# A change to a kernel

A Trainium2 kernel in raw Bass. Each change is traced through the code before it is run; then its result is given, and at the end why.

## The inputs

From the reference program:

~~~python
D_MODEL = 1024
BATCH = 1
SEQ = 256
DEPTH = 1
N_MIXERS = 3
N_LAYERS_A = len(range(0, DEPTH, N_MIXERS))
N_LAYERS_B = len(range(1, DEPTH, N_MIXERS))
N_LAYERS_C = len(range(2, DEPTH, N_MIXERS))
DEEPNORM_ALPHA = (2.0 * DEPTH) ** 0.25
DEEPNORM_BETA = (8.0 * DEPTH) ** -0.25
LN_EPS = 1e-5
A_HEADS = 8
A_HEAD_DIM = D_MODEL // A_HEADS
MOBA_BLOCK = 256
MOBA_TOPK = 3
MOBA_Q_CHUNK = 16
REL_BUCKETS = 32
REL_MAX_DIST = 128
B_GROUPS = 8
B_WIDTH = 2 * D_MODEL
B_CHUNK = 128
C_HEADS = 4
C_KEY_DIM = D_MODEL // 2
C_VAL_DIM = D_MODEL
C_DK = C_KEY_DIM // C_HEADS
C_DV = C_VAL_DIM // C_HEADS
C_GATE_RANK = 16
C_GATE_NORMALIZER = 16.0
C_CHUNK = 64
C_IN_WIDTH = 2 * C_KEY_DIM + 2 * C_VAL_DIM + C_GATE_RANK
N_EXPERTS = 32
TOP_K = 4
D_EXPERT = D_MODEL
SWIGLU_LIMIT = 7.0
SWIGLU_ALPHA = 1.702
MOE_ROW_BLOCK = 128
MIX_WIDTH = D_MODEL
HGRN_WIDTH = MIX_WIDTH // 2
HGRN_HEADS = 4
HGRN_HEAD_DIM = HGRN_WIDTH // HGRN_HEADS
CONV_WIDTH = MIX_WIDTH - HGRN_WIDTH
CONV_K = 3
def setup_inputs(seed=0):
    out = dict(first_inputs(seed))
    for name, value in second_inputs(seed + 1).items():
        if name != "x":
            out[name + "_2"] = value
    return out
def setup_inputs(seed=0):
    import zlib
    import numpy as np
    out = dict(_drawn_inputs(seed))
    spreads = {}
    factors = {'moe_b_gate_up': 8.0, 'moe_b_down': 7.851, 'hgrn_norm_g_2': 2.713}
    for name, (base, spread) in spreads.items():
        noise = np.random.default_rng([zlib.crc32(name.encode()), seed]).standard_normal(out[name].shape)
        drawn = base * np.exp(spread * noise) if base else spread * noise
        out[name] = __import__('jax').numpy.asarray(drawn.astype(out[name].dtype))
    for name, factor in factors.items():
        out[name] = (out[name] * factor).astype(out[name].dtype)
    return out
~~~

## The kernel

This version passes the check below. Parts that the changes do not touch are left out, as marked.

~~~python
from contextlib import ExitStack
import numpy as np
import concourse.bass as bass
from concourse import mybir
P = 128
T, D = 256, 1024
NT = T // P
KC = D // P
H = 8
N_EXP, TOPK, FE = 32, 4, 1024
CAP = 64
EXTRA = T * TOPK // (CAP + 1)
EXTRA_AFTER = 8
RESIDUAL_AT = 24
HG = 4
CB = 4
FF = 2816
FB = FF // P
UPG = FB // 2
LEVELS = (1, 2, 4, 8, 16, 32, 64)
ALPHA = 2.0 ** 0.25
LN_EPS, RMS_EPS = 1e-5, 1e-6
# ... lines 23 to 25 left out
SLOT = 4096
SLOTS = 9
PIECES_E = 6
SPLIT_X, SCRATCH, W2_FIRST, SPLIT_FIRST, SPLIT_LAST = 0, 1, 3, 6, 8
W2_PLACES = 6
SPLITS = 3
IN_PIECES = 14
PAIRS = H // 2
IN_PARTS = 3 * PAIRS
HALF = SLOT // 2
# ... lines 36 to 39 left out
UP, DOWN, PIECES = IN2 + IN_PIECES, IN2 + IN_PIECES + FB, IN2 + IN_PIECES + FB + FB // 2
# ... lines 41 to 78 left out
def build(nc, x, xT, rel_bias, a_w_in, a_w_out, ln_g, ln_b, w_router, b_router, w_gu, b_gu, w_down, b_down,
# ... lines 80 to 83 left out
    with ExitStack() as ctx:
        def sb(name, shape, start, dt=f32):
            return nc.alloc_sbuf_tensor_at(name, shape, dt, offset=SBUF_BASE + 4 * start)
        def sem(name):
            return ctx.enter_context(nc.semaphore(name))
        f32r = mybir.dt.float32r
        ring = sb("ring", [P, SLOTS * SLOT], 0)
        x_hi, x_lo = (sb(n, [P, KC, T], SPLIT_X * SLOT + j * KC * T, f32r) for j, n in enumerate(("x_hi", "x_lo")))
        w_hi, w_lo = (sb(n, [P, SPLITS, HALF], SPLIT_FIRST * SLOT + j * SPLITS * HALF, f32r)
                      for j, n in enumerate(("w_hi", "w_lo")))
        arena = sb("arena", [P, 13720], SLOTS * SLOT)
        cst = sb("cst", [P, CONSTS], SLOTS * SLOT + 13720)
        vrow_a = sb("vrow_a", [P, P], SLOTS * SLOT + 13720 + CONSTS)
        vrow_b = sb("vrow_b", [36, P], SLOTS * SLOT + 13720 + CONSTS + P)
        vcol = sb("vcol", [P, 164], SLOTS * SLOT + 13720 + CONSTS + 2 * P)
        bank = [ctx.enter_context(nc.psum_tensor(f"bank{b}", [P, 512], f32)) for b in range(8)]
        def const(name, rows=P):
            return cst[0:rows, _C[name][0]:_C[name][1]]
        def at(start, *dims, rows=P):
            size = int(np.prod(dims))
            v = arena[0:rows, start:start + size]
            if len(dims) == 2:
                v = v.rearrange("p (a b) -> p a b", a=dims[0])
            if len(dims) == 3:
                v = v.rearrange("p (a b c) -> p a b c", a=dims[0], b=dims[1])
            return v
        def slot(s, a):
# ... lines 111 to 116 stand in the diff
        qT = at(2048, H, T)
        kT = at(4096, H, T)
        v_tok = at(6144, NT, D)
        bias = at(8192, H, T)
        prob = at(11264, 2, 3 * P)
        probT = at(12032, 2, 3 * P)
        OUT_BANKS = (4, 6, 5, 0)
        o_hi, o_lo = (sb(n, [P, H, T], SLOTS * SLOT + start, f32r) for n, start in (("o_hi", 2048), ("o_lo", 4096)))
# ... lines 125 to 133 left out
        row_g = at(8192, D)
        row_b = at(9216, D)
# ... lines 136 to 176 left out
        x2 = at(0, NT, D)
# ... lines 178 to 188 left out
        ss2 = at(11300, 16)
        sq_sum = at(11316, 16)
        post_g = at(11340, D)
        post_b = at(12364, D)
        def scratch(start, *dims):
            start += SCRATCH * SLOT
            v = ring[:, start:start + int(np.prod(dims))]
            return v.rearrange("p (a b) -> p a b", a=dims[0]) if len(dims) == 2 else v
        zl = scratch(0, HG, T)
        kl = scratch(1024, HG, T)
        ql = scratch(2048, HG, T)
        o_tok = scratch(0, NT, 512)
        att = scratch(3072, 8, P)
        att2 = scratch(4096, HG, P)
        lev = scratch(4608, 1 + len(LEVELS), P)
# ... lines 204 to 214 stand in the diff
        attn_w = [sem(f"attn_w{s}") for s in range(8)]
        a_out_in = [sem(f"a_out_in{s}") for s in range(2)]
        hi_ready, lo_ready, piece_used = sem("hi_ready"), sem("lo_ready"), sem("piece_used")
        first_hi, first_lo = sem("first_hi"), sem("first_lo")
        a_hi_ready, a_lo_ready = sem("a_hi_ready"), sem("a_lo_ready")
        ring_in = [sem(f"ring_in{s}") for s in range(SLOTS)]
# ... lines 221 to 250 left out
        var_ready, rough_ready = sem("var_ready"), sem("rough_ready")
# ... lines 252 to 258 left out
        gb_ready, gc_ready, ch_read, conv_ready = sem("gb_ready"), sem("gc_ready"), sem("ch_read"), sem("conv_ready")
        dec_ready, z_ready, ql_ready = sem("dec_ready"), sem("z_ready"), sem("ql_ready")
        lv_ps, lv_ready, o2_ps, o2_sq, o2_ready = (sem("lv_ps"), sem("lv_ready"), sem("o2_ps"), sem("o2_sq"),
                                                   sem("o2_ready"))
        mT_ps, mT_ready, mix_ps, mix_sq, x3_ready = (sem("mT_ps"), sem("mT_ready"), sem("mix_ps"), sem("mix_sq"),
# ... lines 264 to 270 stand in the diff
        EXTRA_ACT = dict(xe=1, xeT=2, sig=3, actT=4, selgT=5, y=6)
        EXTRA_PE = dict(xe=1, xeT=2, gate_up=6, actT=7, selgT=8, down=10, done=11)
        EXTRA_FROM = 2
        def step_of(steps, k, name):
            return k * max(steps.values()) + steps[name]
        def extra_item(k):
            return k * EXTRA_PE["done"] + EXTRA_FROM
# ... lines 278 to 286 left out
        def w2_place(pos, size=HALF):
            start = W2_FIRST * SLOT + pos % W2_PLACES * HALF
            return ring[:, start:start + size]
# ... lines 290 to 332 left out
        def _(sp):
            for j in range(2):
                part = slice(j * HALF // 2, (j + 1) * HALF // 2)
                sp.dma_start(at(0, 2 * D)[:, part], xT[:, part]).then_inc(xb_in if j else xa_in, 16)
                sp.dma_start(a_place(0)[:, part], a_w_in[0, :, part]).then_inc(attn_w[0] if j else first_in, 16)
            for p in range(1, 8):
                sp.dma_start(a_place(p), a_w_in[p, :, :]).then_inc(attn_w[p % 8], 16)
                if p == 1:
                    sp.dma_start(cst[:, :], consts[:, :]).then_inc(rest_in, 16)
            sp.wait_ge(xT_lo, 2)
            sp.dma_start(x_tok, x.rearrange("(t p) d -> p t d", p=P)).then_inc(x_in, 16)
            for p in range(8, IN_PARTS):
                sp.wait_ge(lo_ready, max(p - 7, p - A_PLACES + 1))
                sp.dma_start(a_place(p), a_w_in[p, :, :]).then_inc(attn_w[p % 8], 16)
            def a_free(s):
                return min(2 * (s - A_FIRST) + 2, IN_PARTS) if s != A_FIRST else IN_PARTS
            for g in range(2):
                sp.wait_ge(lo_ready, a_free(A_OUT[g]))
                sp.dma_start(slot(A_OUT[g], 4), a_w_out[g * 512:(g + 1) * 512, :].rearrange("(c p) n -> p c n", p=P)
                             ).then_inc(a_out_in[g], 16)
            def load_piece(n):
                src, row0, a = expert_piece(n % PIECES_E)
                sp.dma_start(slot(n % SLOTS, a),
                             src[n // PIECES_E, row0:row0 + a * P, :].rearrange("(p c) n -> p c n", p=P)
                             ).then_inc(ring_in[n % SLOTS], 16)
            for n in (4, 5, A_FIRST):
                sp.wait_ge(lo_ready, a_free(n))
                load_piece(n)
            for g in range(2):
                sp.wait_ge(lo_ready, OUT1 + 2 * g + 2)
                load_piece(A_OUT[g])
            sp.wait_ge(out_ps, NT)
# ... lines 365 to 368 left out
            for n in range(SLOTS, first_late):
                sp.wait_ge(piece_done, n - SLOTS + 1)
                load_piece(n)
            sp.wait_ge(items_ready, 1)
            n_extra = sp.value_load(item_exp[0:1, EXTRA:EXTRA + 1], min_val=0, max_val=EXTRA)
            with sp.Fori(0, EXTRA) as i:
                with sp.If(i < n_extra):
                    e = sp.value_load(item_exp[0:1, bass.ds(i, 1)], min_val=0, max_val=N_EXP - 1)
                    sp.wait_ge(extra_pe, extra_item(i))
                    for s in range(PIECES_E):
                        src, row0, a = expert_piece(s)
                        sp.dma_start(slot((first_late + s) % SLOTS, a),
                                     src[bass.ds(e, 1), row0:row0 + a * P, :].rearrange("o (p c) n -> p (o c) n", p=P)
                                     ).then_inc(extra_in, 16)
            sp.wait_ge(extra_pe, extra_item(n_extra) - 1)
            for n in range(first_late, N_EXP * PIECES_E):
                sp.wait_ge(piece_done, n - SLOTS + 1)
                load_piece(n)
            def wait_used(pos):
                if pos < 0:
                    sp.wait_ge(piece_done, place_free(W2_FIRST + pos % W2_PLACES // 2))
                elif pos < OUT2_POS:
                    sp.wait_ge(lo_ready, IN2 + pos + 1)
                elif pos < UP_POS:
                    sp.wait_ge(mix_ps, 3 + (pos - OUT2_POS) // 2)
                else:
                    sp.wait_ge(lo_ready, UP + pos - UP_POS + 1)
            for pos, dst, src in w2_loads:
                if OUT2_POS <= pos < UP_POS:
                    wait_used(pos + 1 - W2_PLACES)
# ... lines 399 to 408 stand in the diff
            pool.dma_start(behind_sb, behind[:, :]).then_inc(rel_in, 16)
            pool.dma_start(relb_sb, rel_bias[:, :]).then_inc(rel_in, 16)
            fc = ffn_conv.rearrange("j (f p) -> (j f) p", p=P)
            pool.dma_start(vrow_a[:, :], fc[0:P, :]).then_inc(vrow_in, 16)
            pool.dma_start(vrow_b[0:4, :], fc[P:132, :]).then_inc(vrow_in, 16)
# ... lines 414 to 424 left out
            pool.dma_start(row_g, row(ln_g[0, :], D)).then_inc(ln0_in, 16)
            pool.dma_start(row_b, row(ln_b[0, :], D)).then_inc(ln0_in, 16)
# ... lines 427 to 437 left out
            pool.dma_start(row_g, row(ln_g[1, :], D)).then_inc(ln1_in, 16)
            pool.dma_start(row_b, row(ln_b[1, :], D)).then_inc(ln1_in, 16)
            pool.wait_ge(moe_done, NT)
            pool.dma_start(lev, levels[:, :, :]).then_inc(lev_in, 16)
            pool.wait_ge(x2_ready, NT)
# ... lines 443 to 454 stand in the diff
            def turn(dst, src, rows=P):
                return pe.transpose(dst, src, ident[0:rows, 0:rows])
            def product(p, dst, tokens_stationary=False, fresh=0):
                pe.wait_ge(*((first_lo, 1) if p == 0 else (lo_ready, p + 1)))
                hi, lo = (v[:, p % SPLITS, :].rearrange("p (c n) -> p c n", c=KC) for v in (w_hi, w_lo))
                for j in range(2):
                    part = slice(j * P, (j + 1) * P)
                    for c in range(KC):
                        if p == 0 and j == 0 and c == KC // 2:
                            pe.wait_ge(xT_lo, 2)
                            pe.wait_ge(lo_ready, 1)
                        if fresh and j == 0:
                            pe.wait_ge(hT_hi, fresh * KC - KC + c + 1)
                            pe.wait_ge(hT_lo, fresh * KC - KC + c + 1)
                        for n, (w, a) in enumerate(((hi, x_hi), (hi, x_lo), (lo, x_hi))):
                            lhs, rhs = (a[:, c, part], w[:, c, :]) if tokens_stationary else (w[:, c, part], a[:, c, :])
                            last = mm(dst[:, j * T:(j + 1) * T], lhs, rhs, start=c == 0 and n == 0,
                                      stop=c == KC - 1 and n == 2)
# ... lines 473 to 503 left out
            for r in range(IN_PARTS):
                j, part = r // 3, r % 3
                if r >= 3:
                    pe.wait_ge(*((proj_dve, j) if part == 1 else (proj_act, 2 * j - (part == 0))))
                for half, last in enumerate(product(IN1 + r, bank[4 + part], part == 2)):
                    if half:
                        last.then_inc(proj_ps, 1)
                    elif r == 0:
                        pe.wait_ge(rel_in, 48)
                        mm(bank[7][0:H, :], relb_sb, bucket_sb, start=True, stop=True).then_inc(rel_ps, 1)
# ... lines 514 to 542 left out
            def out_part(q, t):
                pe.wait_ge(lo_ready, OUT1 + q + 1)
                for h in (2 * q, 2 * q + 1):
                    hi, lo = (like(v, OUT1 + q)[:, h % 2, :] for v in (w_hi, w_lo))
                    a_hi, a_lo = (v[:, h, t * P:(t + 1) * P] for v in (o_hi, o_lo))
                    for g in range(2):
                        cols = slice(g * 512, (g + 1) * 512)
# ... lines 550 to 592 left out
            mm(bank[0][:, N_EXP:2 * N_EXP], before, chosen[:, 1, :], start=False, stop=True).then_inc(rank_ps, 1)
# ... lines 594 to 647 left out
            for i in range(N_EXP):
# ... lines 649 to 653 left out
                for s in range(4):
                    n = PIECES_E * i + s
                    pe.wait_ge(ring_in[n % SLOTS], 16 * (n // SLOTS + 1))
                    gate_up(s, slot(n % SLOTS, 2)).then_inc(piece_done, 1)
# ... lines 658 to 692 left out
                for s in range(2):
                    n = PIECES_E * i + 4 + s
                    pe.wait_ge(ring_in[n % SLOTS], 16 * (n // SLOTS + 1))
                    down_e(s, slot(n % SLOTS, 4)).then_inc(piece_done, 1)
                if i == 0:
# ... lines 698 to 700 left out
                    mm(bank[4][:, 3:4], const("incl", N_EXP), blocks, start=True, stop=True).then_inc(span_ps, 1)
                if pause:
# ... lines 703 to 708 left out
                    with pe.Fori(0, EXTRA) as k:
                        with pe.If(k < n_extra):
# ... lines 711 to 718 left out
                            for s in range(4):
                                gate_up(s, slot((PIECES_E * (EXTRA_AFTER + 1) + s) % SLOTS, 2)).then_inc(extra_pe, 1)
# ... lines 721 to 746 left out
            def turn_tokens(src, ready, ps):
# ... lines 748 to 750 left out
                pe.wait_ge(*ready(0))
# ... lines 752 to 754 left out
                pe.wait_ge(*ready(1))
                for b in range(4):
                    half(b, 0, 1)
                    half(b, 1, 1).then_inc(ps, 1)
            turn_tokens(xn, lambda t: (xn_ready, t + 1), hT_ps)
            for r in range(8):
                if r < 4:
                    pe.wait_ge(hT_lo, min(KC, 2 * r + 2))
# ... lines 763 to 780 left out
            done = 0
# ... lines 782 to 805 left out
            def mix(t, g, chunks):
                w = w2_place(OUT2_POS + 2 * g, SLOT).rearrange("p (c n) -> p c n", c=KC)
                for c in chunks:
                    lhs = mixT[:, c, t * P:(t + 1) * P] if c < HG else gb[:, c - HG, t * P:(t + 1) * P]
                    last = mm(bank[2 + 2 * t + g][:, :], lhs, w[:, c, :], start=c == HG, stop=c == HG - 1)
                return last
            pe.wait_ge(conv_ready, CB)
            for g in range(2):
                pe.wait_ge(w2_in[(OUT2_POS + 2 * g) % W2_PLACES], w2_count[OUT2_POS + 2 * g])
                for t in range(NT):
                    mix(t, g, range(HG, KC))
# ... lines 817 to 821 left out
                        last = turn(bank[6 + g][:, j * T + t * P:j * T + (t + 1) * P],
                                    o_tok[:, t, h * P:(h + 1) * P])
                last.then_inc(mT_ps, 1)
            pe.wait_ge(mT_ready, 4)
            for t in range(NT):
# ... lines 827 to 833 stand in the diff
                if f >= 2:
                    pe.wait_ge(up_ready, f - 1)
# ... lines 836 to 864 stand in the diff
            copy = nc.scalar.copy
            activate = nc.scalar.activation
            log_exp = "natural_log_exp_and_others"
            nc.scalar.preload_act_table_set(log_exp)
# ... lines 869 to 875 stand in the diff
                if SPLITS <= p < OUT1 + SPLITS:
                    act.wait_ge(proj_ps, p - SPLITS + 1)
                elif p == OUT1 + SPLITS:
                    act.wait_ge(proj_ps, IN_PARTS)
                elif IN2 <= p < IN2 + SPLITS:
                    act.wait_ge(piece_done, place_free(SPLIT_LAST))
                elif IN2 + SPLITS <= p < UP + SPLITS:
                    act.wait_ge(r2_ps, p - IN2 - SPLITS + 1)
                elif UP + SPLITS <= p < DOWN + SPLITS:
                    act.wait_ge(up_ps, p - UP - SPLITS + 1)
                elif p >= DOWN + SPLITS:
                    act.wait_ge(piece_used, p - DOWN - SPLITS + 1)
                copy(like(w_hi, p), pieces[p][2]).then_inc(hi_ready, 1)
            def evict_hi(first, gain):
                for c in range(KC):
                    if c % 2 == 0:
                        act.wait_ge(hT_ps, first + c // 2 + 1)
                    activate(x_hi[:, c, :], bank[c // 2][:, c % 2 * T:(c % 2 + 1) * T], ACT.Copy,
                             scale=vcol[:, gain + c:gain + c + 1]).then_inc(hT_hi, 1)
# ... lines 895 to 899 left out
            for j in range(2):
                act.wait_ge(xb_in if j else xa_in, 16)
                chunks = slice(j * KC // 2, (j + 1) * KC // 2)
                copy(x_hi[:, chunks, :], x_feat[:, chunks, :]).then_inc(xT_hi, 1)
# ... lines 904 to 906 left out
            def exps(h):
# ... lines 908 to 912 left out
                activate(p[:, P:3 * P], s[:, P:3 * P], ACT.Exp, bias=neg_max[:, h, 1:2],
                         accum_out=prob_sum[:, h, 1:2]).then_inc(exp_ready, 1)
            def take_probs(h):
# ... lines 916 to 918 left out
                copy(probT[:, h % 2, :], bank[2 + h % 2][:, 0:3 * P]).then_inc(pt_ready, 1)
            def take_values(j):
                act.wait_ge(o_ps, j + 1)
                copy(o_hi[:, 2 * j:2 * j + 2, :], bank[7][:, :].rearrange("p (h n) -> p h n", h=2)).then_inc(o_half, 1)
            for r in range(IN_PARTS):
                j, part = r // 3, r % 3
                act.wait_ge(proj_ps, r + 1)
                src = bank[4 + part][:, :].rearrange("p (c n) -> p c n", c=2)
                if part == 0:
                    activate(qT[:, 2 * j:2 * j + 2, :], src, ACT.Copy, scale=float(P) ** -0.5).then_inc(proj_act, 1)
                if part == 2:
                    copy(v_tok[:, :, j * 256:(j + 1) * 256], src).then_inc(proj_act, 1)
# ... lines 931 to 965 left out
            copy(xe, bank[2][:, :]).then_inc(xe_ready, 1)
            act.wait_ge(xeT_ps, 1)
            copy(xe_rows, bank[2][:, :]).then_inc(xeT_ready, 1)
            for i in range(N_EXP):
                act.wait_ge(hg_ready, i + 1)
                activate(sig, hg, ACT.Sigmoid, scale=SWI_ALPHA).then_inc(sig_ready, 1)
                pause = i == EXTRA_AFTER
                if i + 1 < N_EXP and not pause:
                    act.wait_ge(xe_ps, i + 2)
                    copy(xe, bank[2][:, :]).then_inc(xe_ready, 1)
                act.wait_ge(actT_ps, i + 1)
                copy(act_rows, bank[3][:, :]).then_inc(actT_ready, 1)
                if i + 1 < N_EXP and not pause:
                    act.wait_ge(xeT_ps, i + 2)
                    copy(xe_rows, bank[2][:, :]).then_inc(xeT_ready, 1)
                act.wait_ge(selgT_ps, i + 1)
                copy(gate_rows, bank[0][:, 0:T]).then_inc(selgT_ready, 1)
                act.wait_ge(piece_done, PIECES_E * (i + 1))
                copy(y_item, bank[3][:, :]).then_inc(y_ready, 1)
                if pause:
                    act.wait_ge(items_ready, 1)
                    n_extra = act.value_load(item_exp[0:1, EXTRA:EXTRA + 1], min_val=0, max_val=EXTRA)
                    with act.Fori(0, EXTRA) as k:
                        with act.If(k < n_extra):
                            act.wait_ge(extra_pe, step_of(EXTRA_PE, k, "xe") + EXTRA_FROM)
                            copy(xe, bank[2][:, :]).then_inc(extra_act, 1)
                            act.wait_ge(extra_pe, step_of(EXTRA_PE, k, "xeT") + EXTRA_FROM)
                            copy(xe_rows, bank[2][:, :]).then_inc(extra_act, 1)
                            act.wait_ge(extra_dve, step_of(EXTRA_DVE, k, "hg"))
                            activate(sig, hg, ACT.Sigmoid, scale=SWI_ALPHA).then_inc(extra_act, 1)
                            act.wait_ge(extra_pe, step_of(EXTRA_PE, k, "actT") + EXTRA_FROM)
                            copy(act_rows, bank[3][:, :]).then_inc(extra_act, 1)
                            act.wait_ge(extra_pe, step_of(EXTRA_PE, k, "selgT") + EXTRA_FROM)
                            copy(gate_rows, bank[0][:, 0:T]).then_inc(extra_act, 1)
                            act.wait_ge(extra_pe, step_of(EXTRA_PE, k, "down") + EXTRA_FROM)
                            copy(y_item, bank[3][:, :]).then_inc(extra_act, 1)
                    act.wait_ge(xe_ps, i + 2)
                    copy(xe, bank[2][:, :]).then_inc(xe_ready, 1)
                    act.wait_ge(xeT_ps, i + 2)
                    copy(xe_rows, bank[2][:, :]).then_inc(xeT_ready, 1)
            def squares_at(start, size):
                return at(6160 + start, size)
# ... lines 1008 to 1012 left out
            for t in range(NT):
                act.wait_ge(x2_ready, t + 1)
                activate(squares_at(t * D, D), x2[:, t, :], ACT.Square, accum_out=ss[:, t:t + 1]).then_inc(x_sq, 1)
# ... lines 1016 to 1018 left out
            for b in range(2):
# ... lines 1020 to 1022 left out
                activate(z, bank[b][:, :], ACT.Abs).then_inc(f_abs, 1)
                act.wait_ge(f_abs, b + 1)
                link(activate(z, z, ACT.Exp, scale=-1.0))
                activate(z, z, ACT.Ln, bias=1.0).then_inc(f_log, 1)
            for b in range(2):
                act.wait_ge(lfm_ready, b + 1)
                z = k2[:, 2 * b:2 * b + 2, :]
                activate(z, z, ACT.Exp).then_inc(k_ready, 1)
# ... lines 1031 to 1037 left out
            for b in range(2):
                split_hi(IN2 + 7 + b)
                act.wait_ge(r2_ps, 4 + b + 1)
                copy(v2[:, :, b * 256:(b + 1) * 256], both_tiles(4 + b)).then_inc(v_ready, 1)
            for b in range(2):
                split_hi(IN2 + 9 + b)
                act.wait_ge(r2_ps, 6 + b + 1)
                activate(sg2[:, :, b * 256:(b + 1) * 256], both_tiles(6 + b), ACT.Sigmoid).then_inc(g_sig, 1)
            def decay(n):
                act.wait_ge(dec_ready, n + 1)
                activate(zl, zl, ACT.Exp).then_inc(z_ready, 1)
            def take(r, b, dst, done):
                act.wait_ge(r2_ps, r + 1)
                copy(dst[:, 2 * (b % 2):2 * (b % 2) + 2, :].rearrange("p c n -> p (c n)"), bank[b][:, :]
                     ).then_inc(done, 1)
# ... lines 1053 to 1058 left out
            split_hi(IN2 + 13)
# ... lines 1060 to 1062 left out
            split_hi(UP)
# ... lines 1064 to 1067 left out
            for t in range(NT):
                for h in range(HG):
                    last = activate(kl[:, h, t * P:(t + 1) * P], bank[t][:, h * P:(h + 1) * P], ACT.Square,
                                    accum_out=ss[:, 2 + t * HG + h:3 + t * HG + h])
            last.then_inc(o2_sq, 1)
            rough_root(6)
            for g in range(2):
                act.wait_ge(mT_ps, g + 1)
                for j in range(2):
# ... lines 1077 to 1109 stand in the diff
                u = up_sb[:, f % 2, :].rearrange("p (g n) -> p g n", g=2)
                for g in range(2):
                    col = 2 * 2 * FB + g * FB + f
                    last = activate(cv[:, f % 2, g * T:(g + 1) * T], bank[4 + f % 2][:, g * T:(g + 1) * T], ACT.Copy,
                                    scale=vcol[:, col:col + 1])
                last.then_inc(cv_tap, 1)
                copy(u[:, :, 2:T + 2], bank[4 + f % 2][:, :].rearrange("p (g n) -> p g n", g=2)
# ... lines 1117 to 1132 stand in the diff
            link = Link(dve, dve_step)
            tt, ts, stt = dve.tensor_tensor, dve.tensor_scalar, dve.scalar_tensor_tensor
            def split_lo(p):
                dve.wait_ge(hi_ready, p + 1)
                tt(like(w_lo, p), pieces[p][2], like(w_hi, p).bitcast(f32), ALU.subtract).then_inc(lo_ready, 1)
            def evict_lo(first, gain):
                for c in range(KC):
                    if c % 2 == 0:
                        dve.wait_ge(hT_hi, first + c + 2)
                    stt(x_lo[:, c, :], bank[c // 2][:, c % 2 * T:(c % 2 + 1) * T], vcol[:, gain + c:gain + c + 1],
                        x_hi[:, c, :].bitcast(f32), ALU.mult, ALU.subtract).then_inc(hT_lo, 1)
            def split_first(j):
                dve.wait_ge(*((hi_ready, 1) if j else (first_hi, 1)))
                chunks = slice(j * KC // 2, (j + 1) * KC // 2)
                tt(like(w_lo, 0)[:, chunks, :], pieces[0][2][:, chunks, :], like(w_hi, 0)[:, chunks, :].bitcast(f32),
                   ALU.subtract).then_inc(*((lo_ready, 1) if j else (first_lo, 1)))
            for j in range(2):
                dve.wait_ge(xT_hi, j + 1)
                chunks = slice(j * KC // 2, (j + 1) * KC // 2)
                tt(x_lo[:, chunks, :], x_feat[:, chunks, :], x_hi[:, chunks, :].bitcast(f32), ALU.subtract).then_inc(xT_lo, 1)
                split_first(j)
            dve.wait_ge(rel_ps, 1)
            tt(rel_tab, bank[7][0:H, :], behind_sb, ALU.add).then_inc(rel_ready, 1)
# ... lines 1156 to 1165 left out
            def normalise(h):
# ... lines 1167 to 1170 left out
                ts(p[:, P:3 * P], p[:, P:3 * P], prob_inv[:, h, 1:2], None, ALU.mult).then_inc(prob_ready, 1)
            def take_values(j):
                dve.wait_ge(o_half, j + 1)
                tt(o_lo[:, 2 * j:2 * j + 2, :], bank[7][:, :].rearrange("p (h n) -> p h n", h=2),
                   o_hi[:, 2 * j:2 * j + 2, :].bitcast(f32), ALU.subtract).then_inc(o_ready, 1)
            for r in range(IN_PARTS):
                j, part = r // 3, r % 3
                if part == 1:
                    dve.wait_ge(proj_ps, r + 1)
                    dve.tensor_copy(kT[:, 2 * j:2 * j + 2, :], bank[4 + part][:, :].rearrange("p (c n) -> p c n", c=2)
# ... lines 1181 to 1183 left out
                elif part == 1 and j >= 2:
                    take_values(j - 1)
                split_lo(r + SPLITS)
                if r == 2 or part == 1 and j:
# ... lines 1188 to 1192 left out
            split_lo(OUT1 + SPLITS)
            take_values(PAIRS - 1)
            def root_of(n, src, scale, eps):
                c, k = roots[n]
                ts(variance[:, c:c + k], src, scale, eps, ALU.mult, ALU.add).then_inc(var_ready, 1)
            def refine(n):
# ... lines 1199 to 1207 stand in the diff
                root_of(n, src, scale, eps)
                return refine(n)
            dve.wait_ge(ln0_in, 32)
            dve.wait_ge(x_in, 16)
            for t in range(NT):
                dve.wait_ge(out_ps, t + 1)
                for g in range(2):
                    cols = slice(g * 512, (g + 1) * 512)
                    last = stt(h1[:, t, cols], x_tok[:, t, cols], ALPHA, bank[OUT_BANKS[2 * g + t]][:, :], ALU.mult, ALU.add)
# ... lines 1217 to 1225 left out
                r = refine(t)
                link(stt(h1[:, t, :], h1[:, t, :], moments[:, t, 0:1], row_g, ALU.subtract, ALU.mult))
                stt(h1[:, t, :], h1[:, t, :], r, row_b, ALU.mult, ALU.add).then_inc(h1_ready, 1)
# ... lines 1229 to 1235 left out
            ts(gate_s, top8[:, :, 0], -1.0, None, ALU.mult).then_inc(top_ready, 1)
# ... lines 1237 to 1256 left out
            def select_bias(i):
                ts(bias_sel, ones[0:64, 0:CAP], const("own")[0:64, i:i + 1], None, ALU.mult).then_inc(bsel_ready, 1)
# ... lines 1259 to 1266 left out
            ts(place, place, -FAR, None, ALU.add).then_inc(place_ready, 1)
# ... lines 1268 to 1274 left out
            for i in range(N_EXP):
                pause = i == EXTRA_AFTER
                if i == 0:
# ... lines 1278 to 1280 left out
                    dve.tensor_reduce(blocks, over, AX.X, ALU.add).then_inc(blocks_ready, 1)
# ... lines 1282 to 1284 left out
                if i == 1:
                    dve.wait_ge(span_ps, 1)
                    ts(alpha_i, ident, ALPHA, None, ALU.mult).then_inc(alpha_ready, 1)
# ... lines 1288 to 1291 left out
                    stt(owner, const("item"), span[:, 1:2], from_first, ALU.is_lt, ALU.mult).then_inc(owner_ready, 1)
# ... lines 1293 to 1306 left out
                ts(hg, bank[0][:, :], SWI_LIMIT, None, ALU.min).then_inc(hg_ready, 1)
                ts(hu, bank[1][:, :], SWI_LIMIT, -SWI_LIMIT, ALU.min, ALU.max).then_inc(hu_ready, 1)
# ... lines 1309 to 1311 left out
                stt(hu, hu, 1.0, hg, ALU.add, ALU.mult).then_inc(prod_ready, 1)
                dve.wait_ge(prod_ready, i + 1)
                dve.wait_ge(sig_ready, i + 1)
                tt(act_e.rearrange("p c n -> p (c n)"), hu, sig, ALU.mult).then_inc(act_ready, 1)
                if pause:
                    dve.wait_ge(selgT_ps, i + 1)
                    n_extra = dve.value_load(item_exp[0:1, EXTRA:EXTRA + 1], min_val=0, max_val=EXTRA)
                    with dve.Fori(0, EXTRA) as k:
                        with dve.If(k < n_extra):
# ... lines 1321 to 1332 left out
                            ts(hg, bank[0][:, :], SWI_LIMIT, None, ALU.min).then_inc(extra_dve, 1)
                            ts(hu, bank[1][:, :], SWI_LIMIT, -SWI_LIMIT, ALU.min, ALU.max).then_inc(extra_dve, 1)
                            dve.wait_ge(extra_dve, step_of(EXTRA_DVE, k, "hu"))
                            stt(hu, hu, 1.0, hg, ALU.add, ALU.mult).then_inc(extra_dve, 1)
                            dve.wait_ge(extra_dve, step_of(EXTRA_DVE, k, "prod"))
                            dve.wait_ge(extra_act, step_of(EXTRA_ACT, k, "sig"))
                            tt(act_e.rearrange("p c n -> p (c n)"), hu, sig, ALU.mult).then_inc(extra_dve, 1)
# ... lines 1340 to 1351 left out
            for t in range(NT):
                r = refine(2 + t)
                for g in range(2):
                    cols = slice(g * 512, (g + 1) * 512)
# ... lines 1356 to 1361 left out
                stt(x2[:, t, :], x2[:, t, :], r, row_b, ALU.mult, ALU.add).then_inc(x2_ready, 1)
            for t in range(NT):
# ... lines 1364 to 1367 left out
                ts(xn[:, t, :], x2[:, t, :], r, None, ALU.mult).then_inc(xn_ready, 1)
# ... lines 1369 to 1376 left out
            for b in range(2):
                dve.wait_ge(f_log, b + 1)
                cols = slice(2 * b, 2 * b + 2)
                dst = lf[:, cols, :].rearrange("p c n -> p (c n)")
# ... lines 1381 to 1392 left out
            def decays(n):
                src, dst = squares(cum if LEVELS[n] < 64 else cum2, n), squares(zl, n)
# ... lines 1395 to 1397 left out
                tt(dst[:, :, m:2 * m], src[:, :, m:2 * m], mid, ALU.subtract).then_inc(dec_ready, 1)
            decays(0)
            split_lo(IN2 + 5)
            for b in range(2):
                dve.wait_ge(q_sig, b + 1)
                cols = slice(2 * b, 2 * b + 2)
                stt(q2[:, cols, :].rearrange("p c n -> p (c n)"), bank[2 + b][:, :], float(P) ** -0.5,
                    kl[:, cols, :].rearrange("p c n -> p (c n)"), ALU.mult, ALU.mult).then_inc(q_ready, 1)
# ... lines 1406 to 1408 left out
            for b in range(2):
                dve.wait_ge(g_sig, b + 1)
                half = sg2[:, :, b * 256:(b + 1) * 256]
                tt(half, half, bank[6 + b][:, :].rearrange("p (t n) -> p t n", t=NT), ALU.mult).then_inc(g_ready, 1)
# ... lines 1413 to 1447 left out
            tt(ql[:, :, P:T], q2[:, :, P:T], zl[:, :, P:T], ALU.mult).then_inc(ql_ready, 1)
# ... lines 1449 to 1451 left out
            for b in range(2):
                dve.wait_ge(r2_ps, 12 + b + 1)
                cols = slice(2 * b, 2 * b + 2)
# ... lines 1455 to 1459 left out
            for j in range(3):
                for c in range(CB):
                    w = vcol[:, 148 + j * CB + c:149 + j * CB + c]
                    if j == 0:
                        last = ts(gc[:, c, :], cm[:, c, 0:T], w, None, ALU.mult)
                    else:
                        last = stt(gc[:, c, :], cm[:, c, j:j + T], w, gc[:, c, :], ALU.mult, ALU.add)
                link(last)
            for c in range(CB):
                tt(gb[:, c, :], gb[:, c, :], gc[:, c, :], ALU.mult).then_inc(conv_ready, 1)
            dve.wait_ge(o2_sq, 1)
            dve.wait_ge(g_ready, 2)
            r = root(6, ss[:, 2:10], 1.0 / P, RMS_EPS)
            for t in range(NT):
                for h in range(HG):
                    cols = slice(h * P, (h + 1) * P)
# ... lines 1476 to 1512 stand in the diff
                u = up_sb[:, f % 2, :].rearrange("p (g n) -> p g n", g=2)
                y = cv[:, f % 2, :].rearrange("p (g n) -> p g n", g=2)
                for j in range(2):
                    for g in range(2):
                        col = j * 2 * FB + g * FB + f
                        last = stt(y[:, g, :], u[:, g, j:j + T], vcol[:, col:col + 1], y[:, g, :], ALU.mult, ALU.add)
# ... lines 1519 to 1533 stand in the diff
         "post_ffn_g_2")
_WHOLE = ("rel_bias", "a_w_in", "w_in_2", "ffn_w_up_2")
def by_feature(x):
    return np.ascontiguousarray(x.T.reshape(KC, P, T).transpose(1, 0, 2).reshape(P, KC * T))
def by_piece(w):
    return np.ascontiguousarray(w[0].reshape(KC, P, IN_PIECES, 256).transpose(2, 1, 0, 3).reshape(IN_PIECES, P, HALF))
def by_gate(w):
    parts = w[0].reshape(KC, P, 2, FB, P).transpose(3, 1, 0, 2, 4)
    return np.ascontiguousarray(parts.reshape(FB, P, HALF))
def by_pair(w):
    parts = w[0].reshape(KC, P, 3, PAIRS, 256).transpose(3, 2, 1, 0, 4)
# ... lines 1545 to 1567 left out
~~~

## The check

Each version is built for the chip and then run in the instruction-level simulator with its race detector on. The run must end, and the outputs must be finite and agree with the reference within bounds. A version can fail by a data race, a semaphore race, a deadlock, NaN or inf, wrong values, a read of memory that it has not written, or a refusal by the build. The simulator fills memory that was never written with NaN and refuses most reads of bytes that still belong to an earlier tile.

## Change 1, to the kernel above

~~~diff
--- before.py
+++ after.py
@@ -111,6 +111,7 @@
             return ring[:, s * SLOT:(s + 1) * SLOT].rearrange("p (a b) -> p a b", a=a)
         ident, ones = const("ident"), const("ones")
         roots = [(n, 1) for n in range(6)] + [(6, 2 * HG)] + [(n + 7, 1) for n in range(7, 13)]
+        summed = [D if n >= 7 else 1 for n in range(13)]
         variance, inv_root, newton = at(13612, 24), at(13636, 24), at(13660, 24)
         x_tok = at(0, NT, D)
         x_feat = at(0, KC, T)
@@ -204,11 +205,15 @@
         gb = scratch(5632, CB, T)
         mixT = scratch(6656, HG, T)
         x3 = at(4112, NT, D)
-        aT = scratch(0, FB, T)
+        a_hi = sb("a_hi", [P, FB, T], SCRATCH * SLOT, f32r)
+        a_lo = [sb(n, [P, k, T], SLOTS * SLOT + start, f32r) for n, k, start in (("a_lo0", 16, 0), ("a_lo1", FB - 16, 6160))]
+        a32 = at(7696, 2, T)
         up_sb = scratch(5632, 2, 2 * (T + 2))
         cv = scratch(6664, 2, 2 * T)
         sgt = at(10400, 2, T)
-        y_out = at(2048, NT, D)
+        y_out = at(8208, NT, D)
+        def a_lo_of(f):
+            return a_lo[f // 16][:, f % 16, :]
         first_in, rest_in = sem("first_in"), sem("rest_in")
         xa_in, xb_in = sem("xa_in"), sem("xb_in")
         x_in, rel_in, vrow_in = sem("x_in"), sem("rel_in"), sem("vrow_in")
@@ -264,7 +269,7 @@
                                                      sem("x3_ready"))
         x_sq, up_ps, up_ready, up_sig, a_ready = (sem("x_sq"), sem("up_ps"), sem("up_ready"), sem("up_sig"),
                                                   sem("a_ready"))
-        cv_ready, cv_tap, a_prod = sem("cv_ready"), sem("cv_tap"), sem("a_prod")
+        cv_ready, cv_tap = sem("cv_ready"), sem("cv_tap")
         down_ps, down_sq, y_done, out_done = sem("down_ps"), sem("down_sq"), sem("y_done"), sem("out_done")
         dve_step, act_step = sem("dve_step"), sem("act_step")
         EXTRA_DVE = dict(sel=1, bias=2, selg=3, hg=4, hu=5, prod=6, act=7)
@@ -399,10 +404,11 @@
                 else:
                     wait_used(pos - W2_PLACES)
                 sp.dma_start(dst, src).then_inc(w2_in[pos % W2_PLACES], 16)
-            for t in range(NT):
-                sp.wait_ge(y_done, t + 1)
-                sp.dma_start(out[t * P:(t + 1) * P, :], y_out[:, t, :]).then_inc(out_done, 16)
-            sp.wait_ge(out_done, 16 * NT)
+            for n in range(2 * NT):
+                t, cols = n // 2, slice(n % 2 * 512, (n % 2 + 1) * 512)
+                sp.wait_ge(y_done, n + 1)
+                sp.dma_start(out[t * P:(t + 1) * P, cols], y_out[:, t, cols]).then_inc(out_done, 16)
+            sp.wait_ge(out_done, 16 * 2 * NT)
         @block.gpsimd
         def _(pool):
             pool.dma_start(bucket_sb, buckets[:, :]).then_inc(rel_in, 16)
@@ -443,12 +449,10 @@
             pool.dma_start(post_g, row(post_mix_g, D)).then_inc(post_in, 16)
             pool.dma_start(post_b, row(post_ffn_g, D)).then_inc(post_in, 16)
             for f in range(FB):
-                pool.wait_ge(cv_ready, f + 1)
-                y = cv[:, f % 2, :].rearrange("p (g n) -> p g n", g=2)
-                pool.tensor_tensor(aT[:, f, :], y[:, 1, :], y[:, 0, :], ALU.mult).then_inc(a_prod, 1)
-                pool.wait_ge(a_prod, f + 1)
                 pool.wait_ge(up_sig, f + 1)
-                pool.tensor_tensor(aT[:, f, :], aT[:, f, :], sgt[:, f % 2, :], ALU.mult).then_inc(a_ready, 1)
+                if f >= 2:
+                    pool.wait_ge(a_lo_ready, f - 1)
+                pool.tensor_tensor(a32[:, f % 2, :], cv[:, f % 2, T:2 * T], sgt[:, f % 2, :], ALU.mult).then_inc(a_ready, 1)
         @block.tensor
         def _(pe):
             mm = pe.matmul
@@ -827,7 +831,7 @@
                 for g in range(2):
                     mix(t, g, range(HG)).then_inc(mix_ps, 1)
             repeat(6, 6)
-            pe.wait_ge(x3_ready, NT)
+            pe.wait_ge(x3_ready, 2 * NT)
             repeat(6, 3)
             turn_tokens(xn, lambda t: (xn_ready, NT + t + 1), hT_ps)
             for f in range(FB):
@@ -836,29 +840,31 @@
                 for last in product(UP + f, bank[4 + f % 2], fresh=2 * (f == 0)):
                     pass
                 last.then_inc(up_ps, 1)
-            def down(c, t):
+            def down(c, t, g):
                 n = (DOWN + c // 2) % SPLITS
-                hi, lo = (v[:, n, (c % 2) * D:(c % 2 + 1) * D] for v in (w_hi, w_lo))
+                hi, lo = (v[:, n, (c % 2) * D + g * 512:(c % 2) * D + (g + 1) * 512] for v in (w_hi, w_lo))
                 part = slice(t * P, (t + 1) * P)
-                a_hi, a_lo = x_hi[:, c % KC, part], x_lo[:, c % KC, part]
+                a, b = a_hi[:, c, part], a_lo_of(c)[:, part]
+                for k, (x, w) in enumerate(((a, hi), (a, lo), (b, hi))):
+                    last = mm(bank[2 * t + g][:, :], x, w, start=c == 0 and k == 0, stop=c == FB - 1 and k == 2)
+                return last
+            together = FB // 2 - SPLITS
+            for p in range(together):
+                pe.wait_ge(lo_ready, DOWN + p + 1)
+                pe.wait_ge(a_lo_ready, 2 * p + 2)
+                for c in (2 * p, 2 * p + 1):
+                    for t in range(NT):
+                        for g in range(2):
+                            last = down(c, t, g)
+                last.then_inc(piece_used, 1)
+            for t in range(NT):
                 for g in range(2):
-                    cols = slice(g * 512, (g + 1) * 512)
-                    for k, (a, w) in enumerate(((a_hi, hi), (a_hi, lo), (a_lo, hi))):
-                        last = mm(bank[2 * t + g][:, :], a, w[:, cols], start=c == 0 and k == 0,
-                                  stop=c == FB - 1 and k == 2)
-                return last
-            for p in range(FB // 2):
-                pe.wait_ge(lo_ready, DOWN + p + 1)
-                pe.wait_ge(a_lo_ready, p + 1)
-                if p < FB // 2 - 1:
-                    for c in (2 * p, 2 * p + 1):
-                        for t in range(NT):
-                            last = down(c, t)
-                    last.then_inc(piece_used, 1)
-                else:
-                    for t in range(NT):
-                        down(2 * p, t)
-                        down(2 * p + 1, t).then_inc(down_ps, 1)
+                    for p in range(together, FB // 2):
+                        pe.wait_ge(lo_ready, DOWN + p + 1)
+                        pe.wait_ge(a_lo_ready, 2 * p + 2)
+                        for c in (2 * p, 2 * p + 1):
+                            last = down(c, t, g)
+                    last.then_inc(down_ps, 1)
         @block.scalar
         def _(act):
             link = Link(act, act_step)
@@ -869,7 +875,7 @@
             def rough_root(n):
                 c, k = roots[n]
                 act.wait_ge(var_ready, n + 1)
-                link(activate(inv_root[:, c:c + k], variance[:, c:c + k], ACT.Ln))
+                link(activate(inv_root[:, c:c + k], variance[:, c:c + k], ACT.Ln, scale=1.0 / summed[n]))
                 activate(inv_root[:, c:c + k], inv_root[:, c:c + k], ACT.Exp, scale=-0.5).then_inc(rough_ready, 1)
             def split_hi(p):
                 act.wait_ge(pieces[p][0], pieces[p][1])
@@ -1077,33 +1083,28 @@
                     h = 2 * g + j
                     activate(mixT[:, h, :], bank[6 + g][:, j * T:(j + 1) * T], ACT.Copy,
                              scale=vcol[:, 160 + h:161 + h]).then_inc(mT_ready, 1)
-            def squares_of(t, banks, done):
+            def squares_of(t, banks, ps, junk, done):
                 for g, b in enumerate(banks):
                     n = 2 * t + g
-                    activate(squares_at(n * 512, 512), bank[b][:, :], ACT.Square, accum_out=ss2[:, n:n + 1]).then_inc(done, 1)
-            for t in range(NT):
-                act.wait_ge(mix_ps, 2 * t + 2)
-                squares_of(t, (2 + 2 * t, 3 + 2 * t), mix_sq)
+                    act.wait_ge(ps, n + 1)
+                    activate(junk(n * 512, 512), bank[b][:, :], ACT.Square, accum_out=ss2[:, n:n + 1]).then_inc(done, 1)
+            split_hi(UP + 1)
+            for t in range(NT):
+                squares_of(t, (2 + 2 * t, 3 + 2 * t), mix_ps, squares_at, mix_sq)
                 rough_root(7 + 2 * t)
-                act.wait_ge(x3_ready, t + 1)
+                act.wait_ge(x3_ready, 2 * t + 2)
                 activate(squares_at(2 * D + t * D, D), x3[:, t, :], ACT.Square, accum_out=ss2[:, 4 + t:5 + t]).then_inc(x_sq, 1)
                 rough_root(8 + 2 * t)
-            split_hi(UP + 1)
             evict_hi(4, 140)
             split_hi(UP + 2)
             def sigmoid_gate(f):
                 act.wait_ge(cv_ready, f + 1)
-                activate(sgt[:, f % 2, :], cv[:, f % 2, 0:T], ACT.Sigmoid).then_inc(up_sig, 1)
-            def split_a_hi(p):
-                act.wait_ge(a_ready, 2 * p + 2)
-                if p == 0:
-                    act.wait_ge(up_ps, FB)
-                q = 2 * (p % 4)
-                copy(x_hi[:, q:q + 2, :], aT[:, 2 * p:2 * p + 2, :]).then_inc(a_hi_ready, 1)
+                activate(sgt[:, f % 2, :], cv[:, f % 2, 0:T], ACT.Silu).then_inc(up_sig, 1)
+            def split_a_hi(f):
+                act.wait_ge(a_ready, f + 1)
+                copy(a_hi[:, f, :], a32[:, f % 2, :]).then_inc(a_hi_ready, 1)
             for f in range(FB):
                 act.wait_ge(up_ps, f + 1)
-                if f == FB - 1:
-                    split_a_hi(0)
                 split_hi(UP + f + SPLITS)
                 if f >= 2:
                     act.wait_ge(a_ready, f - 1)
@@ -1117,16 +1118,17 @@
                      ).then_inc(up_ready, 1)
                 if f >= 1:
                     sigmoid_gate(f - 1)
-            split_a_hi(1)
+                if f >= 2:
+                    split_a_hi(f - 2)
             sigmoid_gate(FB - 1)
-            for p in range(2, FB // 2):
-                if p + 1 < FB // 2:
-                    split_hi(DOWN + p + 1)
-                split_a_hi(p)
+            split_a_hi(FB - 2)
+            split_hi(DOWN + SPLITS)
+            split_a_hi(FB - 1)
+            for p in range(SPLITS + 1, FB // 2):
+                split_hi(DOWN + p)
             nc.scalar.preload_act_table_set(log_exp)
             for t in range(NT):
-                act.wait_ge(down_ps, t + 1)
-                squares_of(t, (2 * t, 2 * t + 1), down_sq)
+                squares_of(t, (2 * t, 2 * t + 1), down_ps, lambda start, size: scratch(5632 + start, size), down_sq)
                 rough_root(11 + t)
         @block.vector
         def _(dve):
@@ -1199,9 +1201,12 @@
                 c, k = roots[n]
                 v, y, w = (a[:, c:c + k] for a in (variance, inv_root, newton))
                 dve.wait_ge(rough_ready, n + 1)
-                link(tt(w, y, y, ALU.mult))
-                link(tt(w, w, v, ALU.mult))
-                link(ts(w, w, -0.5, 1.5, ALU.mult, ALU.add))
+                if k == 1:
+                    link(stt(w, y, v, y, ALU.mult, ALU.mult))
+                else:
+                    link(tt(w, y, y, ALU.mult))
+                    link(tt(w, w, v, ALU.mult))
+                link(ts(w, w, -0.5 / summed[n], 1.5, ALU.mult, ALU.add))
                 link(tt(y, y, w, ALU.mult))
                 return y
             def root(n, src, scale, eps):
@@ -1476,37 +1481,39 @@
                     last = stt(o_tok[:, t, cols], bank[t][:, cols], r[:, t * HG + h:t * HG + h + 1],
                                sg2[:, t, cols], ALU.mult, ALU.mult)
             last.then_inc(o2_ready, 1)
-            def rms_residual(n, t, sums, banks, gain, base, dst, ready):
-                link(tt(sq_sum[:, t:t + 1], sums[0], sums[1], ALU.add))
-                r = root(n, sq_sum[:, t:t + 1], 1.0 / D, RMS_EPS)
-                for g in range(2):
-                    cols = slice(g * 512, (g + 1) * 512)
-                    last = stt(dst[:, t, cols], bank[banks[g]][:, :], r, gain[:, cols],
-                               ALU.mult, ALU.mult)
+            def rms_residual(n, t, done, banks, gain, base, dst, ready):
+                halves = [slice(g * 512, (g + 1) * 512) for g in range(2)]
+                for g, cols in enumerate(halves):
+                    dve.wait_ge(done, 2 * t + g + 1)
+                    if g:
+                        c = roots[n][0]
+                        ts(variance[:, c:c + 1], ss2[:, 2 * t:2 * t + 1], ss2[:, 2 * t + 1:2 * t + 2], D * RMS_EPS,
+                           ALU.add, ALU.add).then_inc(var_ready, 1)
+                    last = tt(dst[:, t, cols], bank[banks[g]][:, :], gain[:, cols], ALU.mult)
                 link(last)
-                tt(dst[:, t, :], dst[:, t, :], base[:, t, :], ALU.add).then_inc(ready, 1)
+                r = refine(n)
+                for cols in halves:
+                    stt(dst[:, t, cols], dst[:, t, cols], r, base[:, t, cols], ALU.mult, ALU.add).then_inc(ready, 1)
+            split_lo(UP + 1)
             dve.wait_ge(post_in, 32)
             for t in range(NT):
-                dve.wait_ge(mix_sq, 2 * t + 2)
-                rms_residual(7 + 2 * t, t, (ss2[:, 2 * t:2 * t + 1], ss2[:, 2 * t + 1:2 * t + 2]), (2 + 2 * t, 3 + 2 * t), post_g,
-                             x2, x3, x3_ready)
+                rms_residual(7 + 2 * t, t, mix_sq, (2 + 2 * t, 3 + 2 * t), post_g, x2, x3, x3_ready)
                 dve.wait_ge(x_sq, NT + t + 1)
-                r = root(8 + 2 * t, ss2[:, 4 + t:5 + t], 1.0 / D, RMS_EPS)
+                c = roots[8 + 2 * t][0]
+                ts(variance[:, c:c + 1], ss2[:, 4 + t:5 + t], D * RMS_EPS, None, ALU.add).then_inc(var_ready, 1)
+                r = refine(8 + 2 * t)
                 ts(xn[:, t, :], x3[:, t, :], r, None, ALU.mult).then_inc(xn_ready, 1)
-            split_lo(UP + 1)
             evict_lo(KC, 140)
             split_lo(UP + 2)
             for b in range(2):
                 u = up_sb[:, b, :].rearrange("p (g n) -> p g n", g=2)
                 link(dve.memset(u[:, :, 0:2], 0.0))
-            def split_a_lo(p):
-                dve.wait_ge(a_hi_ready, p + 1)
-                q = 2 * (p % 4)
-                tt(x_lo[:, q:q + 2, :], aT[:, 2 * p:2 * p + 2, :], x_hi[:, q:q + 2, :].bitcast(f32), ALU.subtract
-                   ).then_inc(a_lo_ready, 1)
+            def split_a_lo(f):
+                dve.wait_ge(a_hi_ready, f + 1)
+                tt(a_lo_of(f), a32[:, f % 2, :], a_hi[:, f, :].bitcast(f32), ALU.subtract).then_inc(a_lo_ready, 1)
             for f in range(FB):
-                if f == FB - 1:
-                    split_a_lo(0)
+                if f >= 3:
+                    split_a_lo(f - 3)
                 split_lo(UP + f + SPLITS)
                 dve.wait_ge(cv_tap, f + 1)
                 dve.wait_ge(up_ready, f + 1)
@@ -1519,15 +1526,14 @@
                     if j == 0:
                         link(last)
                 last.then_inc(cv_ready, 1)
-            split_a_lo(1)
-            for p in range(2, FB // 2):
-                if p + 1 < FB // 2:
-                    split_lo(DOWN + p + 1)
-                split_a_lo(p)
-            for t in range(NT):
-                dve.wait_ge(down_sq, 2 * t + 2)
-                rms_residual(11 + t, t, (ss2[:, 2 * t:2 * t + 1], ss2[:, 2 * t + 1:2 * t + 2]), (2 * t, 2 * t + 1), post_b, x3,
-                             y_out, y_done)
+            split_a_lo(FB - 3)
+            split_a_lo(FB - 2)
+            split_lo(DOWN + SPLITS)
+            split_a_lo(FB - 1)
+            for p in range(SPLITS + 1, FB // 2):
+                split_lo(DOWN + p)
+            for t in range(NT):
+                rms_residual(11 + t, t, down_sq, (2 * t, 2 * t + 1), post_b, x3, y_out, y_done)
 _USED = ("x", "rel_bias", "a_w_in", "a_w_out", "ln_g", "ln_b", "moe_w_router", "moe_b_router", "moe_w_gate_up",
          "moe_b_gate_up", "moe_w_down", "moe_b_down", "w_in_2", "w_out_2", "conv_w_2", "ffn_w_up_2",
          "ffn_conv_w_2", "ffn_w_down_2", "hgrn_norm_g_2", "pre_mix_g_2", "post_mix_g_2", "pre_ffn_g_2",
~~~

### Trace

1. The diff in order.
- `summed` is added: D for n of 7 and up, else 1.
- `aT` gives way to `a_hi` (scratch 0..5632), `a_lo0` (arena 0..4096), `a_lo1` (6160..7696) and `a32` (7696..8208). `y_out` moves to 8208..10256.
- Semaphore `a_prod` goes.
- SP stores four half rows on `y_done` 1..4.
- Pool does one product per f into `a32`.
- PE waits `x3_ready` 2*NT. `down` takes g, runs pieces 0..7 together, then finishes each bank over pieces 8..10.
- ACT: scaled Ln, `squares_of` waits per bank, `split_hi(UP + 1)` moves earlier, Silu replaces Sigmoid, `split_a_hi` is per f, and the final junk goes to scratch 5632.
- DVE: one-`stt` Newton step, new `rms_residual`, `split_lo(UP + 1)` earlier, `split_a_lo` per f.

2. Space. `a_hi` has 22*256 = 5632 elements, ending where `up_sb` starts; `up_sb` ends at 6664 and `cv` at 7688, under the 8192 of two slots. In the arena: `a_lo0` ends at 4096, `x3` is 4112..6160, `a_lo1` 6*256 ends at 7696, `a32` ends at 8208, `y_out` ends at 10256, `sgt` starts at 10400. No two of these overlap. `a_lo_of(15)` is `a_lo[0]` row 15, `a_lo_of(16)` is `a_lo[1]` row 0, `a_lo_of(21)` row 5 of 6. In range.

3. Do the new tiles land on live bytes? `a_lo0` covers `x2` (0..2048), last read by DVE's `stt` in `rms_residual` for t=1; DVE writes `a_lo` later, after `evict_lo`. The ACT squares junk at 6160..10256 lies under `a_lo1`, `a32` and `y_out`; Pool's first `a32` write waits `up_sig` 1, raised by ACT after those squares, and DVE waited on `x_sq`. The place of `xn` is left out; its PE reads precede `hT_ps`, hence every `a_lo` write. `a_hi` row 0 is written by ACT at f=2, long after the `o_tok` turns it waited on through `mT_ps`. Ordered.

4. The root arithmetic. `ts(variance, ss2[2t], ss2[2t+1], D * RMS_EPS, add, add)` stores S + D*eps. ACT's Ln with `scale=1.0 / summed[n]` gives ln(S/D + eps), and Exp at -0.5 gives y. Then w = y*v*y, times -0.5/D plus 1.5, is the Newton factor. For n=6, k is 8, so the old branch stays, with divisor 1. For n of 0 to 5 the divisor is 1. In `stt(w, y, v, y, ...)`, v is a [P,1] pointer scalar of fp32, and all operands start at partition 0, so the quadrant warning does not apply. Is v read stale on DVE? The Trainium skill's Vector page says queue order alone does not protect a same-engine read after write; here `rough_ready` n+1 follows ACT's wait on `var_ready` n+1, raised by that write. Values agree and the read is ordered.

5. `var_ready` order: DVE raises 7, 8, 9, 10, 11, 12 in sequence, and ACT calls `rough_root` 7, 8, 9, 10, 11, 12. Counts n+1 match.

6. `rms_residual` for t=0: DVE waits `mix_sq` 1, multiplies bank 2 by `post_g`; waits 2, writes variance, multiplies bank 3; `link(last)`; refine; two `stt` raise `x3_ready` to 2. `tt` has one PSUM input, which is legal. ACT is squaring bank 3 while DVE reads bank 2, and bank 2's square was finished by the wait. PE's `mix_ps` goes up t-major, so n+1 names bank 2+n. ACT waits `x3_ready` 2t+2 and PE waits 4, both full counts. DVE's queue is FIFO, and the link sits on the later of the two products. No bank collision.

7. `split_hi(UP + 1)` before the squares: UP is IN2+14, so the wait is `r2_ps` 13. Its load at position UP_POS+1 looks back six places. If `w_out_2` takes four places, as `mix` reads it (two SLOT-sized pieces), that lands on an IN2 piece and not on `mix_ps`. The table itself is left out. With that there is no cycle, and DVE's `split_lo(UP + 1)` needs only this hi copy.

8. The FFN pipeline, first trips. ACT f=0: cv, up copy. f=1: the same, then `sigmoid_gate(0)` after `cv_ready` 1. f=2: waits `a_ready` 1; Pool f=0 needs only `up_sig` 1. Then cv[0] is rewritten, `sigmoid_gate(1)`, `split_a_hi(0)`. DVE f=3 begins with `split_a_lo(0)`, needing `a_hi_ready` 1 from ACT f=2. Runs.

9. Middle trip f=10. ACT waits `a_ready` 9, so Pool item 8: `up_sig` 9 (ACT f=9) and `a_lo_ready` 7, i.e. `split_a_lo(6)` at the start of DVE trip 9, needing `a_hi_ready` 7 from ACT f=8. No loop. Pool rewrites `a32[0]` at item 8 after `split_a_lo(6)`, which follows ACT's copy, so both readers are done. Pool dropped its `cv_ready` wait; `up_sig` follows ACT's `cv_ready` wait, so the `cv` read is ordered transitively. `sgt[1]` rewritten at `sigmoid_gate(9)` was read by Pool item 7, covered by `a_ready` 9. `up_sb[0]` rewritten at f=10 was read by DVE 8, covered by `a_ready` 9.

10. The last trips. `split_hi` in the loop reaches UP+24 = DOWN+2. ACT then: `sigmoid_gate(21)`; `split_a_hi(20)` needs Pool 20, needing `a_lo_ready` 19 from DVE trip 21; `split_hi(DOWN+3)` needs `piece_used` 1, where PE needs `lo_ready` DOWN+1 and `a_lo_ready` 2; `split_a_hi(21)` needs Pool 21, needing `a_lo_ready` 20, DVE's `split_a_lo(19)`. DVE runs 19, 20, DOWN+3, 21, in matching order. `split_hi(DOWN+10)` needs `piece_used` 8, and `together` is 8. Pieces 8, 9, 10 then fill the three split places. No deadlock.

11. `down`: the weight slice starts at (c%2)*1024 + g*512 and is 512 wide, one bank. Each bank 2t+g carries one group, started at c=0, k=0 and stopped at c=21, k=2; other banks interleave, but no other group shares a bank. Banks 0..3 were read by the evictions; PE waited `hT_hi` and `hT_lo` in the first up product. `down_ps` rises to 4 in n order, and ACT's wait n+1 fits. ACT reads bank 0 while PE writes bank 1.

12. ACT's last junk, scratch 5632..7680, covers `up_sb` and `cv`. Pool's last `cv` read comes before `a_ready` 22, then `a_hi_ready`, `a_lo_ready` 22, PE, `down_ps` 1. Covered. `y_done` goes 1..4 as SP counts.

13. Gate value: old was y1*y0*sigmoid(y0); new is Silu(y0)*y1. Equal. The Trainium skill's ScalarE page lists Silu. `a_hi` and `a_lo` are written as float32r by ACT and DVE, and DVE subtracts the bitcast view.

14. Weighing. No failing place was found. The riskiest access is Pool's reuse of `a32[:, f % 2, :]`, closed by `pool.wait_ge(a_lo_ready, f - 1)`. Remaining doubt lies in Silu's treatment by the simulator and in the unprinted `repeat` and buffer lines. The forecast is a pass.

Verdict before the run: it passes the check (chance of passing: 82 in 100).

### Result

The version passed the check. It also gave the right result on a Trainium2 chip.

## Why change 1 passed

A near version failed with a data race:

~~~text
PsumBankConflict: PSUM bank conflict (core 0): Activation READ(bank2) and the earlier DVE READ(bank2) both use PSUM bank 2, partitions 0-31, and nothing orders them: the earlier instruction is DVE instruction #532 and engine Activation is only synchronized with DVE instructions through #530.
Prior Instruction I-8968 : DVE TensorTensor wait:S[mix_ps]>=1 out=[dt.float32@arena_54_set+4112:[[13720, 128], [1, 512]]] in=[dt.float32@bank2_set:[[512, 128], [1, 512]], dt.float32@arena_54_set+11340:[[13720, 128], [1, 512]]] op=AluOpType.mult 
[cut]
~~~

From that version to this one:

~~~diff
--- before.py
+++ after.py
@@ -1482,14 +1482,14 @@
                                sg2[:, t, cols], ALU.mult, ALU.mult)
             last.then_inc(o2_ready, 1)
-            def rms_residual(n, t, ps, done, banks, gain, base, dst, ready):
+            def rms_residual(n, t, done, banks, gain, base, dst, ready):
                 halves = [slice(g * 512, (g + 1) * 512) for g in range(2)]
                 for g, cols in enumerate(halves):
-                    dve.wait_ge(ps, 2 * t + g + 1)
+                    dve.wait_ge(done, 2 * t + g + 1)
+                    if g:
+                        c = roots[n][0]
+                        ts(variance[:, c:c + 1], ss2[:, 2 * t:2 * t + 1], ss2[:, 2 * t + 1:2 * t + 2], D * RMS_EPS,
+                           ALU.add, ALU.add).then_inc(var_ready, 1)
                     last = tt(dst[:, t, cols], bank[banks[g]][:, :], gain[:, cols], ALU.mult)
                 link(last)
-                dve.wait_ge(done, 2 * t + 2)
-                c = roots[n][0]
-                ts(variance[:, c:c + 1], ss2[:, 2 * t:2 * t + 1], ss2[:, 2 * t + 1:2 * t + 2], D * RMS_EPS, ALU.add, ALU.add
-                   ).then_inc(var_ready, 1)
                 r = refine(n)
                 for cols in halves:
@@ -1498,5 +1498,5 @@
             dve.wait_ge(post_in, 32)
             for t in range(NT):
-                rms_residual(7 + 2 * t, t, mix_ps, mix_sq, (2 + 2 * t, 3 + 2 * t), post_g, x2, x3, x3_ready)
+                rms_residual(7 + 2 * t, t, mix_sq, (2 + 2 * t, 3 + 2 * t), post_g, x2, x3, x3_ready)
                 dve.wait_ge(x_sq, NT + t + 1)
                 c = roots[8 + 2 * t][0]
@@ -1534,5 +1534,5 @@
                 split_lo(DOWN + p)
             for t in range(NT):
-                rms_residual(11 + t, t, down_ps, down_sq, (2 * t, 2 * t + 1), post_b, x3, y_out, y_done)
+                rms_residual(11 + t, t, down_sq, (2 * t, 2 * t + 1), post_b, x3, y_out, y_done)
 _USED = ("x", "rel_bias", "a_w_in", "a_w_out", "ln_g", "ln_b", "moe_w_router", "moe_b_router", "moe_w_gate_up",
          "moe_b_gate_up", "moe_w_down", "moe_b_down", "w_in_2", "w_out_2", "conv_w_2", "ffn_w_up_2",
~~~

An easy place to break is `rms_residual`, where DVE multiplies by `gain` a PSUM bank that ACT also squares in `squares_of`. Both are reads, but the PSUM page says that two engines on one bank and quadrant at the same time collide, reads against reads included, and that different addresses do not help.

The line that keeps them apart is `dve.wait_ge(done, 2 * t + g + 1)`. Here `done` is `mix_sq` or `down_sq`, which ACT raises on completing the Square of that very bank. For t=0, g=0 DVE touches bank 2 only at `mix_sq` 1; for g=1 it touches bank 3 only at `mix_sq` 2. ACT may still be squaring bank 3 while DVE reads bank 2, which are different banks.

The near version waited `dve.wait_ge(ps, 2 * t + g + 1)`, on PE's `mix_ps`. That is the same semaphore ACT waits on before its Square, so both readers were released together. The message shows exactly this: `DVE TensorTensor wait:S[mix_ps]>=1` reading bank 2, against an Activation read of bank 2 that nothing orders. Its `done` wait came only after both products. The last call had the same form with `down_ps` and `down_sq` on banks 0 to 3; not run as a separate failure.

The trace in hindsight. Step 6 decided it: it saw that "bank 2's square was finished by the wait", which is the order the near version lacked. Step 12 closes the reuse of scratch 5632 correctly: Pool's `a_ready` 22 leads through ACT and DVE to PE's `a_lo_ready` 22 before `down_ps` 1. Recounted, the tile ends 5632, 7688, 7696, 8208 and 10256 and the `a_lo_ready` counts of steps 9 and 10 hold. 

Step 7 rested on the left-out `w2_loads` table, and step 3 left the place of `xn` open. The pass settles both for the simulator, and with them step 14's doubt about Silu's treatment there; the right result on the chip agrees. Step 14 ranked `a32` as riskiest; the near failure shows that the bank reads were a place that did break.

To carry over. To carry over: when two engines both read one PSUM bank after a matmul, check that the second waits, directly or transitively, on a semaphore the first raises after its read, not only on the matmul's own semaphore, since read against read in one bank and quadrant still conflicts.
